# A change to a kernel

A Trainium2 kernel in raw Bass. Each change is traced through the code before it is run; then its result is given, and at the end why.

## The inputs

From the reference program:

~~~python
D_MODEL = 1024
BATCH = 1
SEQ = 256
DEPTH = 1
MEM_LEN = 256
NSA_HEAD_DIM = 64
NSA_WIDTH = D_MODEL // 2
NSA_HEADS = NSA_WIDTH // NSA_HEAD_DIM
NSA_KV_GROUPS = 2
NSA_Q_PER_KV = NSA_HEADS // NSA_KV_GROUPS
CMP_BLOCK = 32
CMP_STRIDE = 16
CMP_HIDDEN = 2 * NSA_HEAD_DIM
SLC_BLOCK = 64
SLC_TOPN = 16
SLC_QBLOCK = 64
WIN = 512
WIN_QBLOCK = 128
FORCE_SCORE = 1e4
HG_DK = 128
HG_DV = HG_DK
HG_HEADS = (D_MODEL - NSA_WIDTH) // HG_DK
HG_CHUNK = 64
XA_HEADS = 4
XA_HEAD_DIM = D_MODEL // XA_HEADS
PEER_HEADS = 8
PEER_NKEYS = 128
PEER_N_EXPERTS = PEER_NKEYS * PEER_NKEYS
PEER_DKEY = 128
PEER_TOPK = 16
PEER_TOKEN_BLOCK = 128
IN_SPLITS = (NSA_WIDTH,) + (NSA_KV_GROUPS * NSA_HEAD_DIM,) * 6 + (NSA_HEADS * 3,) + (HG_HEADS * HG_DK, HG_HEADS * HG_DK, HG_HEADS * HG_DV, HG_HEADS * HG_DV)
IN_COLS = sum(IN_SPLITS)
LN_EPS = 1e-5
NEG_INF = -1e30
DEEPNORM_ALPHA = (2.0 * DEPTH) ** 0.25
DEEPNORM_BETA = (8.0 * DEPTH) ** -0.25
_drawn_inputs = setup_inputs
def setup_inputs(seed: int = 0) -> dict:
    key = jax.random.key(seed)
    ks = jax.random.split(key, 18)
    def nrm(k, shape, scale):
        return jax.random.normal(k, shape, jnp.float32) * scale
    D = D_MODEL
    return {
        'x': nrm(ks[0], (BATCH, SEQ, D), 1.0),
        'mem': nrm(ks[1], (BATCH, MEM_LEN, D), 1.0),
        'w_in': nrm(ks[2], (DEPTH, D, IN_COLS), D ** -0.5),
        'cmp_pos': nrm(ks[3], (DEPTH, 2, CMP_BLOCK, NSA_HEAD_DIM), 0.1),
        'cmp_w1': nrm(ks[4], (DEPTH, 2, CMP_BLOCK * NSA_HEAD_DIM, CMP_HIDDEN), (CMP_BLOCK * NSA_HEAD_DIM) ** -0.5),
        'cmp_w2': nrm(ks[5], (DEPTH, 2, CMP_HIDDEN, NSA_HEAD_DIM), CMP_HIDDEN ** -0.5),
        'hgrn_lb_logits': nrm(ks[6], (DEPTH + 1, HG_HEADS, HG_DK), 0.5),
        'hgrn_norm_w': 1.0 + nrm(ks[7], (DEPTH, HG_HEADS, HG_DV), 0.02),
        'w_out': nrm(ks[8], (DEPTH, D, D), D ** -0.5 * DEEPNORM_BETA),
        'xa_wq': nrm(ks[9], (DEPTH, D, D), D ** -0.5),
        'xa_wkv': nrm(ks[10], (DEPTH, D, 2 * D), D ** -0.5),
        'xa_wo': nrm(ks[11], (DEPTH, D, D), D ** -0.5 * DEEPNORM_BETA),
        'peer_wq': nrm(ks[12], (DEPTH, D, PEER_HEADS * PEER_DKEY), D ** -0.5),
        'peer_subkeys': nrm(ks[13], (DEPTH, PEER_HEADS, 2, PEER_NKEYS, PEER_DKEY // 2), (PEER_DKEY // 2) ** -0.5),
        'peer_down': nrm(ks[14], (DEPTH, PEER_N_EXPERTS, D), D ** -0.5),
        'peer_up': nrm(ks[15], (DEPTH, PEER_N_EXPERTS, D), DEEPNORM_BETA),
        'ln_g': 1.0 + nrm(ks[16], (DEPTH, 3, D), 0.02),
        'ln_b': nrm(ks[17], (DEPTH, 3, D), 0.02),
    }
def setup_inputs(seed=0):
    import zlib
    import numpy as np
    out = dict(_drawn_inputs(seed))
    spreads = {}
    factors = {'hgrn_norm_w': 3.239}
    for name, (base, spread) in spreads.items():
        noise = np.random.default_rng([zlib.crc32(name.encode()), seed]).standard_normal(out[name].shape)
        drawn = base * np.exp(spread * noise) if base else spread * noise
        out[name] = jnp.asarray(drawn.astype(out[name].dtype))
    for name, factor in factors.items():
        out[name] = (out[name] * factor).astype(out[name].dtype)
    return out
~~~

## The kernel

This version passes the check below. Parts that the changes do not touch are left out, as marked.

~~~python
import numpy as np
import concourse.bass as bass
import concourse.mybir as mybir
FP32 = mybir.dt.float32
F32R = mybir.dt.float32r
BF16 = mybir.dt.bfloat16
U32 = mybir.dt.uint32
U16 = mybir.dt.uint16
ACT = mybir.ActivationFunctionType
ALU = mybir.AluOpType
AX = mybir.AxisListType
P = 128
D = 1024
S = 256
NT = S // P
KD = D // P
HD = 64
NH = 8
G = 2
REP = NH // G
CB, CS = 32, 16
NC = (S - CB) // CS + 1
HH = 4
XH = 4
PH = 8
TOPK = 16
NK = 128
E_TILES = NK * NK // P
# ... lines 29 to 34 left out
def plan():
    tiles, at, use = [], {}, 0
    for name, kind, count in RUNS:
        at[name] = len(tiles)
        for i in range(count):
# ... lines 40 to 42 left out
            else:
# ... lines 44 to 46 left out
                while k < KD:
                    m = min(per, KD - k)
                    tiles.append((name, kind, i, k, m, cols, k == 0, k + m == KD, use))
                    k += m
                use += NT
    return tiles, at, use
# ... lines 53 to 58 stand in the diff
    for name, kind, i, k0, m, cols, first, last, use in TILES:
        if first:
            v = int(name in VECTOR_READS)
            for _ in range(1 if kind == "T" else NT):
                count[v] += 1
                out.append((v, count[v]))
    return out, count
TAKEN, TAKEN_ALL = consumers()
# ... lines 67 to 111 left out
class Steps:
    def __init__(self, engine, semaphore):
        self.engine, self.semaphore, self.count = engine, semaphore, 0
    def __call__(self, instruction):
        instruction.then_inc(self.semaphore, 1)
        self.count += 1
    def wait(self):
        self.engine.wait_ge(self.semaphore, self.count)
def build(nc, a):
    from contextlib import ExitStack
    ctx = ExitStack()
    with ctx:
        base = -(-nc.sbuf_base // 32) * 32
        place = {"at": base}
        def sb(name, shape, dt=FP32, at=None):
            size = int(np.prod(shape[1:])) * {FP32: 4, F32R: 4, BF16: 2, U32: 4}[dt]
            size = -(-size // 32) * 32
            where = place["at"] if at is None else at
            if at is None:
                place["at"] += size
            return nc.alloc_sbuf_tensor_at(name, shape, dt, offset=where)
        def ps(name, shape, dt=FP32):
            return ctx.enter_context(nc.psum_tensor(name, shape, dt))
        def sem(name):
# ... lines 136 to 149 stand in the diff
        score_at = R_at + (E_TILES - 14) * S * 4
        route_s = sb("route_s", [P, PH * NT, 2 * NK], at=score_at)
# ... lines 152 to 159 stand in the diff
        unit_c = sb("unit_c", [P, 2, TOPK, TOPK])
        unit_m = sb("unit_m", [P, 2, TOPK])
        unit_i = sb("unit_i", [P, 2, TOPK], U32)
        unit_if = sb("unit_if", [P, 2, TOPK])
        unit_t = sb("unit_t", [P, TOPK])
        unit_p = sb("unit_p", [P, TOPK], U32)
        unit_ab = sb("unit_ab", [P, 2, TOPK], U32)
        unit_abf = sb("unit_abf", [P, 2, TOPK])
# ... lines 168 to 183 stand in the diff
        xk_at = place["at"]
        xk = sb("xk", [P, KD, S])
        xT = sb("xT", [P, KD, S], at=xk_at)
        xq_at = place["at"]
# ... lines 188 to 228 left out
        QF = sb("QF", [P, HH, S])
        KB = sb("KB", [P, HH, S])
# ... lines 231 to 249 left out
        rstd2 = sb("rstd2", [P, NT, HH], at=route_at + 256)
        psG = [ps(f"psG{i}", [P, 512]) for i in range(2)]
        psS = ps("psS", [P, 1024])
# ... lines 253 to 264 stand in the diff
        took = (act_took, dve_took)
        blocks_ready, hidden_done, hidden_out, tanh_done, gelu_ready = (
            sem("blocks_ready"), sem("hidden_done"), sem("hidden_out"), sem("tanh_done"), sem("gelu_ready"))
        cmp_done, cmp_out = sem("cmp_done"), sem("cmp_out")
        s_done, max_done, exp_done, turned, probsT_ready, pv_done, combined = (
            sem("s_done"), sem("max_done"), sem("exp_done"), sem("turned"), sem("probsT_ready"),
            sem("pv_done"), sem("combined"))
        lb_exp, lb_max = sem("lb_exp"), sem("lb_max")
        att_zero, decay_ready, level_done, level_merged, factors_ready = (
            sem("att_zero"), sem("decay_ready"), sem("level_done"), sem("level_merged"), sem("factors_ready"))
        off_ready, read_done, read_out_ready, var_ready, std_ready, rec_ready = (
            sem("off_ready"), sem("read_done"), sem("read_out_ready"), sem("var_ready"), sem("std_ready"),
            sem("rec_ready"))
        turn_done, turn_hi, turn_lo = sem("turn_done"), sem("turn_hi"), sem("turn_lo")
        norm_ready = sem("norm_ready")
        score_done, score_out = sem("score_done"), sem("score_out")
# ... lines 281 to 290 stand in the diff
            if u < len(UNITS):
                b, g, t = UNITS[u]
                return b, g, t, REP, P * (t + 1)
            if u < XU:
                return 2, 0, u - len(UNITS), NH, NC
            return 3, 0, u - XU, XH, S
        @block.sync
# ... lines 298 to 319 stand in the diff
            sp.wait_ge(out_done, 16 * NT)
        @block.gpsimd
        def _(pool):
            for dst, name in ((pos, "pos"), (w1, "w1"), (w2, "w2")):
                pool.dma_start(dst[:], a[name]).then_inc(comp_in, 16)
            for dst, name in ((ident, "ident"), (identb, "identb"), (iota, "iota"), (causal, "causal"),
                              (cmp_mask, "cmp_mask"), (cmp_any, "cmp_any")):
                pool.dma_start(dst[:], a[name]).then_inc(const_in, 16)
            pool.dma_start(lb[:, 0:2, :], a["lb"]).then_inc(rec_in, 16)
            pool.dma_start(norm_w[:], a["norm_w"].broadcast_to([P, 512])).then_inc(rec_in, 16)
            for i, name in enumerate(("ln_g", "ln_b")):
                pool.dma_start(ln_gb[:, i, :], a[name][0:1, :].broadcast_to([P, D])).then_inc(ln_in, 16)
            pool.memset(att[:], 0.0).then_inc(att_zero, 1)
            pool.wait_ge(act_took, 2)
            for g in range(G):
                for par in range(2):
                    pool.dma_start(kcp[par * HD:(par + 1) * HD, :, g, 0:S - par],
                                   kvc[g * HD:(g + 1) * HD, :, par:S]).then_inc(shift_in, 16)
            pool.wait_ge(hidden_done, 1)
            pool.dma_start(level_mask[:], a["level_mask"]).then_inc(mask_in, 16)
            pool.dma_start(x_tok[:], a["x_tok"]).then_inc(xtok_in, 16)
            pool.wait_ge(norm_ready, NT)
            for i, name in enumerate(("ln_g", "ln_b")):
# ... lines 343 to 382 stand in the diff
                    return
                act.wait_ge(tile_used, n + 1)
                if kind == "T":
                    src = psG[use % 2][:, 0:S]
                    if name == "hf":
                        act.activation(Fa[:, i * S:(i + 1) * S], src, ACT.Tanh, scale=0.5).then_inc(act_took, 1)
# ... lines 389 to 391 left out
                    dst = {"kc": kvc[:, 0, :], "vc": kvc[:, 1, :], "ks": kT[0][:], "kw": kT[1][:],
# ... lines 393 to 396 left out
                for t in range(NT):
                    src = psG[(use + t) % 2]
# ... lines 399 to 408 left out
            def exp_unit(u):
# ... lines 410 to 418 left out
                for r in range(heads):
                    last = act.activation(probs[:, r * S:r * S + keys], psS[:, r * S:r * S + keys], ACT.Exp,
# ... lines 421 to 423 left out
            def take_probsT(u):
# ... lines 425 to 428 left out
                if b == 2:
                    act.activation(probsT[0:NC, 0:NH * P], psT[0:NC, 0:NH * P], ACT.Copy).then_inc(probsT_ready, 1)
                else:
                    w = heads * P * (keys // P)
                    act.activation(probsT[:, 0:w], psT[:, 0:w], ACT.Copy).then_inc(probsT_ready, 1)
            act.wait_ge(x_in, 16)
            act.activation(o_hi[:], xT[:], ACT.Copy).then_inc(split_hi, 1)
            for n in range(DEPTH):
# ... lines 437 to 439 left out
            for what, i in ORDER:
                if what == "gemm":
# ... lines 442 to 448 stand in the diff
                        act.activation(b_hi[:], memT[:], ACT.Copy).then_inc(split_hi, 1)
                elif what == "gelu":
                    act.wait_ge(hidden_done, 1)
                    act.activation(hx[:], psM[:, 0:2 * G * NC], ACT.Copy).then_inc(hidden_out, 1)
                    act.wait_ge(hidden_out, 2)
                    act.activation(hy[:], hy[:], ACT.Tanh, scale=(2 / np.pi) ** 0.5).then_inc(tanh_done, 1)
                elif what == "compressed":
                    act.wait_ge(cmp_done, 1)
                    act.activation(kcmp[:], psM[:, 128:128 + NC], ACT.Copy)
                    act.activation(vcmp[:], psM[0:NC, 256:256 + P], ACT.Copy).then_inc(cmp_out, 1)
# ... lines 459 to 475 left out
                elif what == "turn":
                    t = i % 2
                    dst = o_hi if i // 2 % 2 == 0 else b_hi
                    act.wait_ge(turn_done, i + 1)
                    act.activation(dst[:, :, t * P:(t + 1) * P],
                                   (psS, psT)[t][:].rearrange("p (k c) -> p k c", c=P), ACT.Copy).then_inc(turn_hi, 1)
# ... lines 482 to 516 stand in the diff
        @block.vector
        def _(dve):
            step = Steps(dve, dve_step)
            def rest(n):
# ... lines 521 to 534 stand in the diff
                if not last:
                    return
                src, dst = (x_tok, x1) if name == "wo" else (x1, x2)
                if name == "wo" and i == 0:
                    dve.wait_ge(xtok_in, 16)
                dve.wait_ge(tile_used, n + 1)
# ... lines 541 to 642 left out
            for what, i in ORDER:
# ... lines 644 to 742 left out
                elif what == "turn":
                    t = i % 2
                    dst, rounded = (o_lo, o_hi) if i // 2 % 2 == 0 else (b_lo, b_hi)
# ... lines 746 to 750 left out
                elif what == "norm":
                    w, t = i
                    step.wait()
# ... lines 754 to 756 left out
            PER = 27
            dve.wait_ge(subk_in, 32)
            dve.wait_ge(score_out, PH * NT)
# ... lines 760 to 775 stand in the diff
                    did(dve.max_index(out_i[:, 0:8], out_v[:, 0:8], values))
                    did(dve.match_replace(spare, out_v[:, 0:8], values, LOWEST))
                    mine()
# ... lines 779 to 834 stand in the diff
            step(dve.reciprocal(gate_z[:], gate_z[:]))
# ... lines 836 to 862 stand in the diff
                    dve.wait_ge(tile_used, j + (N1 + E_TILES - 3))
                dve.tensor_tensor(a_lo[slot][:], H[:, bass.ds(j, 1), :].rearrange("p a t -> p (a t)"),
# ... lines 865 to 874 stand in the diff
                    z = x2[:, t, c * 512:(c + 1) * 512]
                    step(dve.scalar_tensor_tensor(out=z, in0=z, scalar=ALPHA,
                                                  in1=(psS, psT)[t][:, c * 512:(c + 1) * 512],
                                                  op0=ALU.mult, op1=ALU.add))
                    step.wait()
                    step(dve.bn_stats(stats2[:, t, c, :], z))
                step.wait()
# ... lines 882 to 884 left out
        def _(pe):
# ... lines 886 to 889 left out
            def gemm(n):
                name, kind, i, k0, m, cols, first, last, use = TILES[n]
                act_hi_t, act_lo_t = (b_hi, b_lo) if name in ("mk", "mv", "xq", "pq") else (o_hi, o_lo)
                pe.wait_ge(lo_done, n + 1)
# ... lines 894 to 897 left out
                if first:
                    for u in range(use, use + (1 if kind == "T" else NT)):
                        if u >= 2:
                            v, count = TAKEN[u - 2]
                            pe.wait_ge(took[v], count)
# ... lines 903 to 909 stand in the diff
                else:
                    for t in range(NT):
                        for kk in range(m):
# ... lines 913 to 919 stand in the diff
                b, g, t, heads, keys = unit(u)
                if u == 0:
                    pe.wait_ge(const_in, 16 * 6)
                    pe.wait_ge(act_took, TAKEN[TILES[AT["vg"]][8] + 1][1])
                if b == 2:
                    pe.wait_ge(cmp_out, 1)
                    pe.wait_ge(exp_done, u)
                    for h in range(NH):
                        at = h // REP * HD
                        col = h // REP * 512 + h % REP * 16
                        mm = pe.matmul(psS[:, col:col + NC], qT[at:at + HD, h % REP, t * P:(t + 1) * P],
# ... lines 931 to 935 left out
                if b == 3:
# ... lines 937 to 939 left out
                    for h in range(XH):
                        for kk in range(2):
                            mm = pe.matmul(psS[:, h * S:(h + 1) * S], xq[:, 2 * h + kk, t * P:(t + 1) * P],
# ... lines 943 to 999 left out
            for what, i in ORDER:
# ... lines 1001 to 1054 left out
                elif what == "turn":
# ... lines 1056 to 1068 left out
                    for k in range(KD):
                        if i < 2:
                            src = (o_acc if k < 4 else oh)[:, t, k % 4 * P:(k % 4 + 1) * P]
                        else:
                            src = (x1, xo, x2)[i // 2 - 1][:, t, k * P:(k + 1) * P]
                        mm = pe.transpose((psS, psT)[t][:, k * P:(k + 1) * P], src, ident[:])
# ... lines 1075 to 1078 left out
            for u in range(PH * NT):
# ... lines 1080 to 1082 left out
                mm = pe.matmul((psO, psS)[u % 4 // 2][:, u % 2 * 512:u % 2 * 512 + S], qryT[:, h, t * P:(t + 1) * P], subk[:, h, :],
                               start=True, stop=True)
                mm.then_inc(score_done, 1)
            def down(j, i, first):
                n = j + N1
                s = (N1 + i) % DEPTH
                pe.wait_ge(lo_done, n + 1)
                if not first:
                    pe.wait_ge(h_out, j - 1)
                wh = hi[s][:].rearrange("p (k c) -> p k c", c=P)
                wl = lo[s][:].rearrange("p (k c) -> p k c", c=P)
                for k in range(KD):
# ... lines 1095 to 1128 stand in the diff
                s = (N1 + i) % DEPTH
                for t in range(NT):
                    cut = slice(t * P, (t + 1) * P)
                    for left, right, st, sp in ((a_hi[i], hi[s], start, False), (a_hi[i], lo[s], False, False),
                                                (a_lo[i], hi[s], False, stop)):
                        for c in range(2):
# ... lines 1135 to 1143 stand in the diff
                up(E_TILES - 4 + i, i, False, i == 3)
def tile_of(w):
    return w.reshape(KD, P, P).transpose(1, 0, 2).reshape(P, D)
def stream(w_in, w_out, xa_wq, xa_wkv, xa_wo, peer_wq):
    cuts = np.cumsum([512] + [P] * 6 + [24] + [512] * 4)
    qa, kc, vc, ks, vs, kw, vw, ga, qb, fb, ib, gb = np.split(w_in, cuts[:-1], axis=1)
# ... lines 1150 to 1154 left out
    for n, (name, kind, i, k0, m, cols, first, last, use) in enumerate(TILES):
# ... lines 1156 to 1161 left out
def constants():
    bf = np.dtype("bfloat16")
    i = np.arange(P)
    s, t = i[:, None], i[None, :]
    masks = np.zeros((P, 8, P), np.float32)
    masks[:, 0] = s == t
    for j in range(1, 8):
        masks[:, j] = (((s ^ t) >> (j - 1)) == 1) & (t > s)
# ... lines 1170 to 1176 stand in the diff
            "cmp_any": valid.any(-1).astype(np.float32),
            "level_mask": masks.astype(bf)}
def kernel(x, mem, w_in, cmp_pos, cmp_w1, cmp_w2, hgrn_lb_logits, hgrn_norm_w, w_out,
# ... lines 1180 to 1212 left out
~~~

## The check

Each version is built for the chip and then run in the instruction-level simulator with its race detector on. The run must end, and the outputs must be finite and agree with the reference within bounds. A version can fail by a data race, a semaphore race, a deadlock, NaN or inf, wrong values, a read of memory that it has not written, or a refusal by the build. The simulator fills memory that was never written with NaN and refuses most reads of bytes that still belong to an earlier tile.

## Change 1, to the kernel above

~~~diff
--- before.py
+++ after.py
@@ -53,6 +53,8 @@
 TILES, AT, USES = plan()
 N1 = len(TILES)
 DEPTH = 4
+EARLY = 8
+HALF = E_TILES // 2
 VECTOR_READS = ("wo", "xo")
 def consumers():
     count, out = [0, 0], []
@@ -136,14 +138,19 @@
             return ctx.enter_context(nc.semaphore(name))
         ident = sb("ident", [P, P])
         identb = sb("identb", [P, P], BF16)
-        iota = sb("iota", [P, P], BF16)
+        iota = sb("iota", [P, P])
         x2 = sb("x2", [P, NT, D])
         B_at = place["at"]
         b_hi = sb("b_hi", [P, KD, S], F32R)
         b_lo = sb("b_lo", [P, KD, S], F32R)
-        raw = [sb(f"raw{i}", [P, D]) for i in range(2)]
         hi = [sb(f"hi{i}", [P, D], F32R) for i in range(DEPTH)]
-        lo = [sb(f"lo{i}", [P, D], F32R) for i in range(DEPTH)]
+        raw, lo = [], []
+        def raw_slot(i):
+            at = place["at"]
+            raw.append(sb(f"raw{i}", [P, D]))
+            lo.append(sb(f"lo{i}", [P, D], F32R, at=at))
+        for i in range(DEPTH):
+            raw_slot(i)
         R_at = place["at"]
         H = sb("H", [P, E_TILES, S])
         late_at = place["at"]
@@ -152,8 +159,9 @@
         place["at"] = late_at + 2 * 1024
         chosen = sb("chosen", [P, 2, PH * NT, TOPK])
         chosen_s = sb("chosen_s", [P, PH * NT, TOPK])
+        i1T = sb("i1T", [P, S])
         i2T = sb("i2T", [P, S])
-        igT = sb("igT", [P, S, 2])
+        gT = sb("gT", [P, S])
         route_at = place["at"]
         unit_s = sb("unit_s", [P, 2, NK])
         unit_w = sb("unit_w", [P, 2, NK])
@@ -168,16 +176,15 @@
         iota16 = sb("iota16", [P, TOPK])
         gate_z = sb("gate_z", [P, PH * NT], at=route_at)
         hold_v = sb("hold_v", [P, 8])
-        hold_p = sb("hold_p", [P, 8])
-        ig_now = [sb(f"ig_now{i}", [P, 4, 2]) for i in range(2)]
+        one2 = [sb(f"one2_{i}", [P, 4, NK]) for i in range(2)]
+        one1 = [sb(f"one1_{i}", [P, 4, HALF]) for i in range(2)]
         assert place["at"] <= nc.sbuf_usable_end, place["at"] - nc.sbuf_usable_end
-        one2 = [sb(f"one2_{i}", [P, 4, NK], at=B_at + 2048 * i) for i in range(2)]
-        one1 = [sb(f"one1_{i}", [P, 4, NK], at=B_at + 4096 + 2048 * i) for i in range(2)]
         ln_last = sb("ln_last", [P, 2, D], at=B_at)
         a_hi = [sb(f"act_hi{i}", [P, S], F32R, at=B_at + 8192 + 1024 * i) for i in range(4)]
         a_lo = [sb(f"act_lo{i}", [P, S], F32R, at=B_at + 12288 + 1024 * i) for i in range(4)]
         place["at"] = R_at
-        raw += [sb(f"raw{i}", [P, D]) for i in (2, 3)]
+        for i in range(DEPTH, EARLY):
+            raw_slot(i)
         o_hi = sb("o_hi", [P, KD, S], F32R)
         o_lo = sb("o_lo", [P, KD, S], F32R)
         ln_gb = sb("ln_gb", [P, 2, D])
@@ -253,12 +260,12 @@
         psT = ps("psT", [P, 1024])
         psO = ps("psO", [P, 1024])
         psM = psO[:, 512:1024]
-        raw_in = [sem(f"raw_in{i}") for i in range(4)]
-        table_in = [sem(f"table_in{i}") for i in range(2)]
+        raw_in = [sem(f"raw_in{i}") for i in range(EARLY)]
+        table_in = [sem(f"table_in{i}") for i in range(DEPTH)]
         hi_done, lo_done, tile_used = sem("hi_done"), sem("lo_done"), sem("tile_used")
         x_in, mem_in, const_in, comp_in = sem("x_in"), sem("mem_in"), sem("const_in"), sem("comp_in")
         rec_in, xtok_in, subk_in, ln_in = sem("rec_in"), sem("xtok_in"), sem("subk_in"), sem("ln_in")
-        shift_in, out_done, hold_ready = sem("shift_in"), sem("out_done"), sem("hold_ready")
+        shift_in, out_done = sem("shift_in"), sem("out_done")
         mask_in = sem("mask_in")
         split_hi, split_lo = sem("split_hi"), sem("split_lo")
         act_took, dve_took = sem("act_took"), sem("dve_took")
@@ -281,10 +288,9 @@
         h_out, routed = sem("h_out"), sem("routed")
         shifted, gate_exp, gate_ready, index_done, index_out = (
             sem("shifted"), sem("gate_exp"), sem("gate_ready"), sem("index_done"), sem("index_out"))
-        one2_ready, one1_ready, gates_done, gated = (
-            sem("one2_ready"), sem("one1_ready"), sem("gates_done"), sem("gated"))
+        one_ready, gates_done, gated = sem("one_ready"), sem("gates_done"), sem("gated")
         act_hi, act_lo = sem("act_hi"), sem("act_lo")
-        act_step, dve_step, pool_step = sem("act_step"), sem("dve_step"), sem("pool_step")
+        dve_step = sem("dve_step")
         block = ctx.enter_context(nc.Block())
         XU = len(UNITS) + NT
         def unit(u):
@@ -298,22 +304,20 @@
         def _(sp):
             sp.dma_start(xT[:], a["xT"]).then_inc(x_in, 16)
             for n in range(N1):
-                if n >= 4:
-                    sp.wait_ge(lo_done, n - 3)
-                sp.dma_start(raw[n % 4][:], a["w_stream"][n]).then_inc(raw_in[n % 4], 16)
+                if n >= EARLY:
+                    sp.wait_ge(tile_used, n - EARLY + 1)
+                sp.dma_start(raw[n % EARLY][:], a["w_stream"][n]).then_inc(raw_in[n % EARLY], 16)
                 if n == 3:
                     sp.dma_start(memT[:], a["memT"]).then_inc(mem_in, 16)
-            for j in range(2):
-                sp.wait_ge(lo_done, N1 + j - 1)
-                sp.dma_start(raw[j][:], a["down"][j]).then_inc(table_in[j], 16)
-            with sp.Fori(1, E_TILES // 2) as it:
-                for i in range(2):
-                    sp.wait_ge(lo_done, it * 2 + (N1 + i - 1))
-                    sp.dma_start(raw[i][:], a["down"][it * 2 + i]).then_inc(table_in[i], 16)
-            with sp.Fori(0, E_TILES // 2) as it:
-                for i in range(2):
-                    sp.wait_ge(lo_done, it * 2 + (N1 + E_TILES + i - 1))
-                    sp.dma_start(raw[i][:], a["up"][it * 2 + i]).then_inc(table_in[i], 16)
+            def table(name, j, i, used):
+                sp.wait_ge(tile_used, used)
+                sp.dma_start(raw[(N1 + i) % DEPTH][:], a[name][j]).then_inc(table_in[i], 16)
+            with sp.Fori(0, E_TILES // DEPTH) as it:
+                for i in range(DEPTH):
+                    table("down", it * DEPTH + i, i, it * DEPTH + (N1 + i - DEPTH + 1))
+            with sp.Fori(0, E_TILES // DEPTH) as it:
+                for i in range(DEPTH):
+                    table("up", it * DEPTH + i, i, it * DEPTH + (N1 + E_TILES + i - DEPTH + 1))
             for t in range(NT):
                 sp.wait_ge(norm_ready, 2 * NT + t + 1)
                 sp.dma_start(a["out"][t * P:(t + 1) * P, :], x2[:, t, :]).then_inc(out_done, 16)
@@ -343,40 +347,21 @@
                 pool.dma_start(ln_gb[:, i, :], a[name][1:2, :].broadcast_to([P, D])).then_inc(ln_in, 16)
             pool.dma_start(subk[:], a["subk"]).then_inc(subk_in, 16)
             pool.dma_start(iota16[:], a["iota16"]).then_inc(subk_in, 16)
-            pool.memset(hold_p[:], 0.0).then_inc(hold_ready, 1)
-            pool.wait_ge(hold_ready, 1)
-            pool.wait_ge(index_out, 3)
-            step = Steps(pool, pool_step)
-            def group(g, slot, first):
-                pool.tensor_copy(ig_now[slot][:], igT[:, bass.ds(g * 4, 4), :]).then_inc(pool_step, 1)
-                pool.wait_ge(pool_step, g + 1)
-                if not first:
-                    pool.wait_ge(gates_done, g - 1)
-                pool.tensor_tensor(hold_p[:, 0:1], hold_p[:, 1:2], hold_p[:, 1:2], ALU.add)
-                for i in range(4):
-                    last = pool.tensor_scalar(one1[slot][:, i, :], iota[:], ig_now[slot][:, i, 0:1],
-                                              ig_now[slot][:, i, 1:2], ALU.is_equal, ALU.mult)
-                last.then_inc(one1_ready, 1)
-            for i in range(2):
-                group(i, i, True)
-            with pool.Fori(1, S // 8) as it:
-                for i in range(2):
-                    group(it * 2 + i, i, False)
-            pool.wait_ge(gates_done, S // 4)
+            pool.wait_ge(h_out, E_TILES)
             for i, name in enumerate(("ln_g", "ln_b")):
                 pool.dma_start(ln_last[:, i, :], a[name][2:3, :].broadcast_to([P, D])).then_inc(ln_in, 16)
         @block.scalar
         def _(act):
-            step = Steps(act, act_step)
             def split(n):
-                act.wait_ge(raw_in[n % 4], 16 * (n // 4 + 1))
+                act.wait_ge(raw_in[n % EARLY], 16 * (n // EARLY + 1))
                 if n >= DEPTH:
                     act.wait_ge(tile_used, n - DEPTH + 1)
-                act.activation(hi[n % DEPTH][:], raw[n % 4][:], ACT.Copy).then_inc(hi_done, 1)
+                act.activation(hi[n % DEPTH][:], raw[n % EARLY][:], ACT.Copy).then_inc(hi_done, 1)
             def split_table(n, i, arrived):
-                act.wait_ge(table_in[i % 2], arrived)
+                s = (N1 + i) % DEPTH
+                act.wait_ge(table_in[i % DEPTH], arrived)
                 act.wait_ge(tile_used, n - DEPTH + 1)
-                act.activation(hi[(N1 + i) % DEPTH][:], raw[i % 2][:], ACT.Copy).then_inc(hi_done, 1)
+                act.activation(hi[s][:], raw[s][:], ACT.Copy).then_inc(hi_done, 1)
             def take(n):
                 name, kind, i, k0, m, cols, first, last, use = TILES[n]
                 if not last or name in VECTOR_READS:
@@ -442,7 +427,7 @@
                     if i + DEPTH < N1:
                         split(i + DEPTH)
                     else:
-                        split_table(i + DEPTH, i + DEPTH - N1, 16 * ((i + DEPTH - N1) // 2 + 1))
+                        split_table(i + DEPTH, i + DEPTH - N1, 16 * ((i + DEPTH - N1) // DEPTH + 1))
                     take(i)
                     if i == AT["hq"]:
                         act.wait_ge(mem_in, 16)
@@ -482,35 +467,43 @@
             for u in range(PH * NT):
                 act.wait_ge(score_done, u + 1)
                 act.activation(route_s[:, u, :], (psO, psS)[u % 4 // 2][:, u % 2 * 512:u % 2 * 512 + S], ACT.Copy).then_inc(score_out, 1)
-            def activations(it):
+            def activations(j, i):
+                split_table(j + (N1 + DEPTH), i, (j + (DEPTH - i)) * (16 // DEPTH) + 16)
+                act.activation(H[:, bass.ds(j, 1), :].rearrange("p a t -> p (a t)"), psG[i % 2][:, 0:S],
+                               ACT.Gelu).then_inc(h_out, 1)
+            with act.Fori(0, HALF // 8) as it:
                 for i in range(8):
-                    j = it * 8 + i
-                    split_table(j + (N1 + DEPTH), i + DEPTH, it * 64 + 16 * ((i + DEPTH) // 2 + 1))
-                    act.activation(H[:, bass.ds(j, 1), :].rearrange("p a t -> p (a t)"), psG[i % 2][:, 0:S],
-                                   ACT.Gelu).then_inc(h_out, 1)
-            with act.Fori(0, E_TILES // 8 - 2) as it:
-                activations(it)
-            with act.Fori(E_TILES // 8 - 2, E_TILES // 8) as it:
-                act.wait_ge(routed, it)
-                activations(it)
+                    activations(it * 8 + i, i % DEPTH)
             act.wait_ge(shifted, 1)
             act.activation(chosen_s[:], chosen_s[:], ACT.Exp).then_inc(gate_exp, 1)
+            for i in range(2):
+                activations(HALF + i, i)
+            act.wait_ge(index_done, 3)
             for q in range(3):
-                act.wait_ge(index_done, 3)
-                dst = (igT[:, :, 0], i2T[:], igT[:, :, 1])[q]
-                act.activation(dst, psO[:, q * S:(q + 1) * S], ACT.Copy).then_inc(index_out, 1)
+                act.activation((i1T, i2T, gT)[q][:], psO[:, q * S:(q + 1) * S], ACT.Copy).then_inc(index_out, 1)
+            for i in range(2, 4):
+                activations(HALF + i, i)
+            with act.Fori(HALF // 4 + 1, E_TILES // 4) as it:
+                for i in range(4):
+                    activations(it * 4 + i, i)
             def round_act(j, slot, first=False):
                 if not first:
                     act.wait_ge(tile_used, j + (N1 + E_TILES - 3))
                 act.activation(a_hi[slot][:], H[:, bass.ds(j, 1), :].rearrange("p a t -> p (a t)"), ACT.Copy)\
                     .then_inc(act_hi, 1)
+            def ahead(j, i):
+                split_table(j + (N1 + E_TILES), i, (j + (E_TILES - i)) * (16 // DEPTH) + 16)
+                round_act(j, i)
             act.wait_ge(gated, S // 4)
             for i in range(4):
                 round_act(i, i, True)
-            with act.Fori(0, E_TILES // 4 - 1) as it:
+            with act.Fori(1, HALF // 4) as it:
                 for i in range(4):
-                    round_act(it * 4 + (i + 4), i)
-                    split_table(it * 4 + (N1 + E_TILES + 4 + i), i, it * 32 + 16 * (E_TILES // 2 + (i + 4) // 2 + 1))
+                    ahead(it * 4 + i, i)
+            act.wait_ge(gated, S // 2)
+            with act.Fori(HALF // 4, E_TILES // 4) as it:
+                for i in range(4):
+                    ahead(it * 4 + i, i)
             for t in range(NT):
                 act.wait_ge(var_ready, 2 + 2 * NT + t)
                 act.activation(std2[:, t, 0:1], mv2[:, t, 1:2], ACT.Sqrt).then_inc(std_ready, 1)
@@ -521,14 +514,13 @@
                 dve.wait_ge(hi_done, n + 1)
                 if n >= DEPTH:
                     dve.wait_ge(tile_used, n - DEPTH + 1)
-                src = raw[n % 4] if n < N1 else raw[(n - N1) % 2]
-                dve.tensor_tensor(lo[n % DEPTH][:], src[:], hi[n % DEPTH][:].bitcast(FP32), ALU.subtract)\
+                s = n % (EARLY if n < N1 else DEPTH)
+                dve.tensor_tensor(lo[s][:], raw[s][:], hi[n % DEPTH][:].bitcast(FP32), ALU.subtract)\
                     .then_inc(lo_done, 1)
             def rest_table(n, i):
                 dve.wait_ge(hi_done, n + 1)
-                dve.wait_ge(tile_used, n - DEPTH + 1)
                 s = (N1 + i) % DEPTH
-                dve.tensor_tensor(lo[s][:], raw[i % 2][:], hi[s][:].bitcast(FP32), ALU.subtract)\
+                dve.tensor_tensor(lo[s][:], raw[s][:], hi[s][:].bitcast(FP32), ALU.subtract)\
                     .then_inc(lo_done, 1)
             def add_residual(n):
                 name, kind, i, k0, m, cols, first, last, use = TILES[n]
@@ -760,16 +752,16 @@
             step(dve.memset(hold_v[:], 0.0))
             step.wait()
             c0 = step.count
-            with dve.Fori(0, E_TILES // 8) as it:
+            with dve.Fori(0, HALF // 8) as it:
                 mark = {"n": 0}
                 def did(instruction):
                     instruction.then_inc(dve_step, 1)
                     mark["n"] += 1
                 def mine():
-                    dve.wait_ge(dve_step, it * PER + (c0 + mark["n"]))
+                    dve.wait_ge(dve_step, it * (2 * PER) + (c0 + mark["n"]))
                     dve.tensor_copy(hold_v[:, 0:1], hold_v[:, 1:2])
                 def ahead(i):
-                    rest_table(it * 8 + (N1 + DEPTH + i), i + DEPTH)
+                    rest_table(it * 8 + (N1 + DEPTH + i), i)
                 def best(values, spare, out_v, out_i):
                     did(dve.max(out_v[:, 0:8], values))
                     mine()
@@ -779,56 +771,56 @@
                     did(dve.max(out_v[:, 8:16], spare))
                     mine()
                     did(dve.max_index(out_i[:, 8:16], out_v[:, 8:16], spare))
-                ahead(0)
-                did(dve.tensor_copy(unit_s[:].rearrange("p c n -> p (c n)"),
-                                    route_s[:, bass.ds(it, 1), :].rearrange("p a n -> p (a n)")))
-                mine()
-                best(unit_s[:, 0, :], unit_w[:, 0, :], unit_m[:, 0, :], unit_i[:, 0, :])
-                ahead(1)
-                best(unit_s[:, 1, :], unit_w[:, 1, :], unit_m[:, 1, :], unit_i[:, 1, :])
-                mine()
-                did(dve.tensor_copy(unit_if[:], unit_i[:]))
-                ahead(2)
-                cand = unit_c[:, 0, :, :]
-                did(dve.tensor_tensor(cand, unit_m[:, 0, :].unsqueeze(2).broadcast_to([P, TOPK, TOPK]),
-                                      unit_m[:, 1, :].unsqueeze(1).broadcast_to([P, TOPK, TOPK]), ALU.add))
-                mine()
-                best(cand.rearrange("p a b -> p (a b)"), unit_w[:].rearrange("p c n -> p (c n)"),
-                     unit_t[:], unit_p[:])
-                ahead(3)
-                mine()
-                did(dve.tensor_copy(chosen_s[:, bass.ds(it, 1), :].rearrange("p a k -> p (a k)"), unit_t[:]))
-                did(dve.tensor_scalar(unit_ab[:, 0, :], unit_p[:], 4, None, ALU.logical_shift_right))
-                did(dve.tensor_scalar(unit_ab[:, 1, :], unit_p[:], 15, None, ALU.bitwise_and))
-                mine()
-                did(dve.tensor_copy(unit_abf[:], unit_ab[:]))
-                mine()
-                ahead(4)
-                did(dve.tensor_tensor(unit_c[:].rearrange("p c k a -> p (c k) a"),
-                                      iota16[:].unsqueeze(1).broadcast_to([P, 2 * TOPK, TOPK]),
-                                      unit_abf[:].rearrange("p c k -> p (c k)").unsqueeze(2)
-                                      .broadcast_to([P, 2 * TOPK, TOPK]), ALU.is_equal))
-                mine()
-                ahead(5)
-                for c in range(2):
-                    did(dve.tensor_tensor(unit_c[:, c, :, :], unit_c[:, c, :, :],
-                                          unit_if[:, c, :].unsqueeze(1).broadcast_to([P, TOPK, TOPK]), ALU.mult))
-                mine()
-                ahead(6)
-                did(dve.tensor_reduce(chosen[:, 0, bass.ds(it, 1), :].rearrange("p a k -> p (a k)"),
-                                      unit_c[:, 0, :, :], AX.X, ALU.add))
-                did(dve.tensor_reduce(chosen[:, 1, bass.ds(it, 1), :].rearrange("p a k -> p (a k)"),
-                                      unit_c[:, 1, :, :], AX.X, ALU.add))
-                mine()
-                assert mark["n"] == PER, mark
-                dve.tensor_copy(unit_t[:, 0:1], unit_t[:, 1:2]).then_inc(routed, 1)
-                ahead(7)
-            step.count = c0 + PER * (E_TILES // 8)
-            dve.wait_ge(routed, E_TILES // 8)
+                def route(r):
+                    u = it * 2 + r
+                    ahead(4 * r)
+                    did(dve.tensor_copy(unit_s[:].rearrange("p c n -> p (c n)"),
+                                        route_s[:, bass.ds(u, 1), :].rearrange("p a n -> p (a n)")))
+                    mine()
+                    best(unit_s[:, 0, :], unit_w[:, 0, :], unit_m[:, 0, :], unit_i[:, 0, :])
+                    best(unit_s[:, 1, :], unit_w[:, 1, :], unit_m[:, 1, :], unit_i[:, 1, :])
+                    ahead(4 * r + 1)
+                    mine()
+                    did(dve.tensor_copy(unit_if[:], unit_i[:]))
+                    cand = unit_c[:, 0, :, :]
+                    did(dve.tensor_tensor(cand, unit_m[:, 0, :].unsqueeze(2).broadcast_to([P, TOPK, TOPK]),
+                                          unit_m[:, 1, :].unsqueeze(1).broadcast_to([P, TOPK, TOPK]), ALU.add))
+                    mine()
+                    best(cand.rearrange("p a b -> p (a b)"), unit_w[:].rearrange("p c n -> p (c n)"),
+                         unit_t[:], unit_p[:])
+                    ahead(4 * r + 2)
+                    mine()
+                    did(dve.tensor_copy(chosen_s[:, bass.ds(u, 1), :].rearrange("p a k -> p (a k)"), unit_t[:]))
+                    did(dve.tensor_scalar(unit_ab[:, 0, :], unit_p[:], 4, None, ALU.logical_shift_right))
+                    did(dve.tensor_scalar(unit_ab[:, 1, :], unit_p[:], 15, None, ALU.bitwise_and))
+                    mine()
+                    did(dve.tensor_copy(unit_abf[:], unit_ab[:]))
+                    mine()
+                    did(dve.tensor_tensor(unit_c[:].rearrange("p c k a -> p (c k) a"),
+                                          iota16[:].unsqueeze(1).broadcast_to([P, 2 * TOPK, TOPK]),
+                                          unit_abf[:].rearrange("p c k -> p (c k)").unsqueeze(2)
+                                          .broadcast_to([P, 2 * TOPK, TOPK]), ALU.is_equal))
+                    mine()
+                    ahead(4 * r + 3)
+                    for c in range(2):
+                        did(dve.tensor_tensor(unit_c[:, c, :, :], unit_c[:, c, :, :],
+                                              unit_if[:, c, :].unsqueeze(1).broadcast_to([P, TOPK, TOPK]), ALU.mult))
+                    mine()
+                    did(dve.tensor_reduce(chosen[:, 0, bass.ds(u, 1), :].rearrange("p a k -> p (a k)"),
+                                          unit_c[:, 0, :, :], AX.X, ALU.add))
+                    did(dve.tensor_reduce(chosen[:, 1, bass.ds(u, 1), :].rearrange("p a k -> p (a k)"),
+                                          unit_c[:, 1, :, :], AX.X, ALU.add))
+                    mine()
+                route(0)
+                route(1)
+                assert mark["n"] == 2 * PER, mark
+            step.count = c0 + PER * PH * NT
+            step.wait()
             step(dve.tensor_copy(gate_z[:], chosen_s[:, :, 0]))
             step.wait()
             dve.tensor_tensor(chosen_s[:], chosen_s[:], gate_z[:].unsqueeze(2).broadcast_to([P, PH * NT, TOPK]),
                               ALU.subtract).then_inc(shifted, 1)
+            rest_table(N1 + HALF + DEPTH, 0)
             dve.wait_ge(gate_exp, 1)
             step(dve.tensor_reduce(gate_z[:], chosen_s[:], AX.X, ALU.add))
             step.wait()
@@ -836,27 +828,38 @@
             step.wait()
             dve.tensor_tensor(chosen_s[:], chosen_s[:], gate_z[:].unsqueeze(2).broadcast_to([P, PH * NT, TOPK]),
                               ALU.mult).then_inc(gate_ready, 1)
-            def one_hot(g, slot, first):
+            for i in range(1, 4):
+                rest_table(N1 + HALF + DEPTH + i, i)
+            def one_hot(g, slot, half, first=False):
                 if not first:
                     dve.wait_ge(gates_done, g - 1)
                 for i in range(4):
-                    last = dve.tensor_scalar(one2[slot][:, i, :], iota[:], i2T[:, bass.ds(g * 4 + i, 1)], None,
-                                             ALU.is_equal)
-                last.then_inc(one2_ready, 1)
-            def apply_gates(g, slot):
+                    t = g * 4 + (i - half * S)
+                    dve.tensor_scalar(one2[slot][:, i, :], iota[:], i2T[:, bass.ds(t, 1)], None, ALU.is_equal)
+                    last = dve.tensor_scalar(one1[slot][:, i, :], iota[:, half * HALF:(half + 1) * HALF],
+                                             i1T[:, bass.ds(t, 1)], gT[:, bass.ds(t, 1)], ALU.is_equal, ALU.mult)
+                last.then_inc(one_ready, 1)
+            def apply_gates(g, slot, half):
                 dve.wait_ge(gates_done, g + 1)
-                h = H[:, :, bass.ds(g * 4, 4)].rearrange("p j t -> p t j")
-                dve.tensor_tensor(h, psG[slot][:].rearrange("p (t j) -> p t j", j=NK), h, ALU.mult)\
-                    .then_inc(gated, 1)
+                h = H[:, half * HALF:(half + 1) * HALF, bass.ds(g * 4 - half * S, 4)].rearrange("p j t -> p t j")
+                dve.tensor_tensor(h, psO[:, slot * 512:slot * 512 + 4 * HALF].rearrange("p (t j) -> p t j", j=HALF),
+                                  h, ALU.mult).then_inc(gated, 1)
             dve.wait_ge(index_out, 3)
-            one_hot(0, 0, True)
-            one_hot(1, 1, True)
-            apply_gates(0, 0)
-            with dve.Fori(0, S // 8 - 1) as it:
-                for i in range(2):
-                    one_hot(it * 2 + (2 + i), i, False)
-                    apply_gates(it * 2 + (1 + i), 1 - i)
-            apply_gates(S // 4 - 1, 1)
+            one_hot(0, 0, 0, True)
+            for i in range(4):
+                rest_table(N1 + HALF + 2 * DEPTH + i, i)
+                one_hot(i + 1, (i + 1) % 2, 0, i == 0)
+                if i == 0:
+                    dve.wait_ge(h_out, HALF)
+                apply_gates(i, i % 2, 0)
+            with dve.Fori(1, HALF // 4 - 1) as it:
+                for i in range(4):
+                    rest_table(it * 4 + (N1 + HALF + 2 * DEPTH + i), i)
+                    one_hot(it * 4 + (i + 1), (i + 1) % 2, 0)
+                    apply_gates(it * 4 + i, i % 2, 0)
+            for g in range(S // 4 - 4, S // 4):
+                one_hot(g + 1, (g + 1) % 2, int(g + 1 == S // 4))
+                apply_gates(g, g % 2, 0)
             def rest_act(j, slot, first=False):
                 dve.wait_ge(act_hi, j + 1)
                 if not first:
@@ -865,10 +868,23 @@
                                   a_hi[slot][:].bitcast(FP32), ALU.subtract).then_inc(act_lo, 1)
             for i in range(4):
                 rest_act(i, i, True)
-            with dve.Fori(0, E_TILES // 4 - 1) as it:
+            dve.wait_ge(h_out, E_TILES)
+            with dve.Fori(1, HALF // 4) as it:
                 for i in range(4):
-                    rest_act(it * 4 + (i + 4), i)
-                    rest_table(it * 4 + (N1 + E_TILES + 4 + i), i)
+                    j = it * 4 + i
+                    rest_act(j, i)
+                    rest_table(j + (N1 + E_TILES), i)
+                    one_hot(j + (HALF - 3), (i + 1) % 2, 1)
+                    apply_gates(j + (HALF - 4), i % 2, 1)
+            for g in range(S // 2 - 4, S // 2):
+                if g + 1 < S // 2:
+                    one_hot(g + 1, (g + 1) % 2, 1)
+                apply_gates(g, g % 2, 1)
+            with dve.Fori(HALF // 4, E_TILES // 4) as it:
+                for i in range(4):
+                    j = it * 4 + i
+                    rest_act(j, i)
+                    rest_table(j + (N1 + E_TILES), i)
             dve.wait_ge(tile_used, N1 + 2 * E_TILES)
             for t in range(NT):
                 for c in range(2):
@@ -903,7 +919,7 @@
                 s = n % DEPTH
                 if kind == "T":
                     wh = hi[s][:].rearrange("p (k c) -> p k c", c=P)
-                    wl = lo[s][:].rearrange("p (k c) -> p k c", c=P)
+                    wl = lo[n % EARLY][:].rearrange("p (k c) -> p k c", c=P)
                     for k in range(KD):
                         mm = three(psG[use % 2][:, 0:S], wh[:, k, :], wl[:, k, :], act_hi_t[:, k, :],
                                    act_lo_t[:, k, :], k == 0, k == KD - 1)
@@ -913,7 +929,7 @@
                             cut = slice(kk * cols, (kk + 1) * cols)
                             k = k0 + kk
                             mm = three(psG[(use + t) % 2][:, 0:cols], act_hi_t[:, k, t * P:(t + 1) * P],
-                                       act_lo_t[:, k, t * P:(t + 1) * P], hi[s][:, cut], lo[s][:, cut],
+                                       act_lo_t[:, k, t * P:(t + 1) * P], hi[s][:, cut], lo[n % EARLY][:, cut],
                                        k == 0, k == KD - 1)
                 mm.then_inc(tile_used, 1)
             def scores(u):
@@ -1095,34 +1111,41 @@
                     mm = three(psG[i % 2][:, 0:S], wh[:, k, :], wl[:, k, :], b_hi[:, k, :], b_lo[:, k, :],
                                k == 0, k == KD - 1)
                 mm.then_inc(tile_used, 1)
-            for j in range(4):
-                down(j, j, j < 2)
-            with pe.Fori(1, E_TILES // 4) as it:
-                for i in range(4):
-                    down(it * 4 + i, i, False)
-            pe.wait_ge(gate_ready, 1)
-            pe.wait_ge(score_out, PH * NT)
-            for q in range(3):
-                for t in range(NT):
-                    src = (chosen[:, 0], chosen[:, 1], chosen_s[:])[q]
-                    mm = pe.transpose(psO[:, q * S + t * P:q * S + (t + 1) * P],
-                                      src[:, t * PH:(t + 1) * PH, :].rearrange("p h k -> p (h k)"), ident[:])
-                mm.then_inc(index_done, 1)
-            def gates(g, slot, first):
-                pe.wait_ge(one2_ready, g + 1)
-                pe.wait_ge(one1_ready, g + 1)
+            def gates(g, slot, first=False):
+                pe.wait_ge(one_ready, g + 1)
                 if not first:
                     pe.wait_ge(gated, g - 1)
                 for i in range(4):
-                    mm = pe.matmul(psG[slot][:, i * NK:(i + 1) * NK], one2[slot][:, i, :], one1[slot][:, i, :],
-                                   start=True, stop=True)
+                    mm = pe.matmul(psO[:, slot * 512 + i * HALF:slot * 512 + (i + 1) * HALF], one2[slot][:, i, :],
+                                   one1[slot][:, i, :], start=True, stop=True)
                 mm.then_inc(gates_done, 1)
-            pe.wait_ge(h_out, E_TILES)
-            for i in range(2):
-                gates(i, i, True)
-            with pe.Fori(1, S // 8) as it:
-                for i in range(2):
-                    gates(it * 2 + i, i, False)
+            for j in range(4):
+                down(j, j, j < 2)
+            with pe.Fori(1, HALF // 4) as it:
+                for i in range(4):
+                    down(it * 4 + i, i, False)
+            for i in range(4):
+                down(HALF + i, i, False)
+                if i == 1:
+                    pe.wait_ge(gate_ready, 1)
+                    pe.wait_ge(score_out, PH * NT)
+                    for q in range(3):
+                        for t in range(NT):
+                            src = (chosen[:, 0], chosen[:, 1], chosen_s[:])[q]
+                            mm = pe.transpose(psO[:, q * S + t * P:q * S + (t + 1) * P],
+                                              src[:, t * PH:(t + 1) * PH, :].rearrange("p h k -> p (h k)"), ident[:])
+                        mm.then_inc(index_done, 1)
+            for i in range(4):
+                down(HALF + 4 + i, i, False)
+                if i == 0:
+                    pe.wait_ge(index_out, 3)
+                gates(i, i % 2, i < 2)
+            with pe.Fori(1, HALF // 4 - 1) as it:
+                for i in range(4):
+                    down(it * 4 + (HALF + 4 + i), i, False)
+                    gates(it * 4 + i, i % 2)
+            for g in range(S // 4 - 4, S // 4):
+                gates(g, g % 2)
             def up(j, i, start, stop):
                 pe.wait_ge(lo_done, j + (N1 + E_TILES + 1))
                 pe.wait_ge(act_lo, j + 1)
@@ -1135,9 +1158,21 @@
                             mm = pe.matmul((psS, psT)[t][:, c * 512:(c + 1) * 512], left[:, cut],
                                            right[:, c * 512:(c + 1) * 512], start=st, stop=sp)
                 mm.then_inc(tile_used, 1)
+            def round_of(it):
+                for i in range(4):
+                    up(it * 4 + i, i, False, False)
+                    gates(it * 4 + (HALF + i), i % 2)
             for i in range(4):
                 up(i, i, i == 0, False)
-            with pe.Fori(1, E_TILES // 4 - 1) as it:
+                gates(HALF + i, i % 2)
+            with pe.Fori(1, HALF // 4 - 1) as it:
+                round_of(it)
+            for i in range(4):
+                if i < 2:
+                    gates(S // 2 - 4 + 2 * i, 0)
+                    gates(S // 2 - 3 + 2 * i, 1)
+                up(HALF - 4 + i, i, False, False)
+            with pe.Fori(HALF // 4, E_TILES // 4 - 1) as it:
                 for i in range(4):
                     up(it * 4 + i, i, False, False)
             for i in range(4):
@@ -1170,7 +1205,7 @@
     tok = (np.arange(NT)[None, :] * P + i[:, None])
     valid = (np.arange(NC) * CS + CB - 1)[None, None, :] <= tok[:, :, None]
     return {"ident": np.eye(P, dtype=np.float32), "identb": np.eye(P).astype(bf),
-            "iota": np.broadcast_to(i, (P, P)).astype(bf),
+            "iota": np.broadcast_to(i, (P, P)).astype(np.float32),
             "iota16": np.broadcast_to(np.arange(TOPK), (P, TOPK)).astype(np.float32),
             "causal": np.where(t > s, -1e30, 0.0).astype(bf),
             "cmp_mask": np.where(valid, 0.0, -1e30).astype(np.float32),
~~~

### Trace

1. The hunks, in order.
- Constants: `EARLY = 8`, `HALF = 64`.
- `iota` becomes fp32. `raw[i]` and `lo[i]` share an address, four pairs before `R_at`. `igT` becomes `i1T` and `gT`. `one2`/`one1` move from `B_at` to the late area. Four more pairs go at `R_at`.
- Semaphores: eight `raw_in`, four `table_in`; `one_ready` replaces two; the hold, act and pool step semaphores go.
- SP: loads wait on `tile_used`. Pool: its one-hot work goes, and `ln_last` waits for `h_out` 128.
- ACT: new slots, and `activations`/`ahead` are split into halves.
- DVE: `rest`, `rest_table`, two routes per trip, one-hots and gating in halves.
- PE: `lo[n % EARLY]`, gates in psO, interleaved with `down` and `up`. Host `iota` is fp32.

2. Space. Before `R_at`: two raws go (-8192), `iota` gains 256. Late area: `i1T + i2T + gT` is 3072 bytes, as `i2T + igT` was. `hold_p` and `ig_now` go (-96); `one2` adds 4096 and `one1` 2048. The late end moves by -7936 + 6048 = -1888 bytes, so the printed assert still holds. The R chain gains 8192 in raws, so its absolute end moves by +256. Its remaining tensors are left out. Relative to `route_s`, `iota16` and `route_at`, that chain slides up 8 KiB; whether a live tensor now meets one of them cannot be seen.

3. In-place split. Does `lo[s]` overwrite raw before ACT has read it? `rest` waits `hi_done >= n+1`, which ACT raises on reading `raw[n % EARLY]`. The subtract has identical input and output patterns, and the Trainium skill page on VectorE gives fp32 `tensor_tensor` no two-port mode, so no second half runs ahead. Closed.

4. Reloading a slot. SP waits `tile_used >= n - 7`, so for n=8 gemm 0 has finished with `lo[0]`. Table tile j goes to `(N1+j) % 4` after `tile_used >= N1+j-3`. Any stream tile in that physical slot is congruent mod 4 and below N1+j, hence at most N1+j-4: finished. The `tile_used` wait removed from `rest_table` is carried by SP, the DMA, `table_in`, ACT and `hi_done`.

5. `table_in` counts. ACT at j=0, i=0 asks (0+4)*4+16 = 32, the second load (tile 4). At j=13, i=1: 16*4+16 = 80, the fifth load (tile 17, 17//4+1 = 5). At j=127, i=3: 128*4+16 = 528, load 33, up tile 3. In `ahead` at j=4, i=0: 132*4+16 = 544, load 34, up tile 4. The last, j=127: 252*4+16 = 1024, load 64. Each slot has one load in flight, so no wait is met by a mixture.

6. Routing. One route has 1 + 15 + 1 + 1 + 3 + 1 + 1 + 2 + 2 = 27 instructions, agreeing with `PER`. Eight trips of 54 give 432 = 27*16, which the new `step.count` adds to `c0`. Every read of a new value follows `mine()`; the route ends in one, so the next unit's overwrite of `unit_s` is ordered. `chosen` is complete before `gate_ready`.

7. H over `route_s`. `route_s` starts at tile 114 of H. The `routed` wait is gone; can Gelu overwrite unread scores? ACT's first loop reaches only j=63, then `act.wait_ge(shifted, 1)`, raised after `step.wait()` at all 432 steps. Closed.

8. Around the middle. DVE's loop finishes residual tiles 4..67; hi for 67 needs down 63, available. After `shifted`, DVE waits for hi of 68: ACT does Exp, then `activations(64)`, needing down 64, whose lo is ready. DVE raises `gate_ready`; PE after down 65 transposes; ACT after 65 waits `index_done` 3, copies, and continues with 66. PE's downs 66 and 67 need `h_out` 65 and 66. Down 66 passes on 65; ACT then splits 70 and raises 67. DVE's 69..71 follow. No cycle.

9. First half gating. DVE does one-hots 0, 1..4, 5..60, 61..64 and applies 0..63. PE does downs 68..71 with gates 0..3, then 72..127 with 4..59, then gates 60..63. At trip 0 DVE's tile 72 needs down 68, issued before gates 0. A middle trip, it=7, i=2: tile 102 needs down 98, and PE has down 98 before gates 30. Residuals end at 14*4+75 = 131, up tile 3. One-hot g+1 waits `gates_done >= g`, freeing its slot; gates g waits `gated >= g-1`.

10. psO. The index transposes use columns 0..767, and `pe.wait_ge(index_out, 3)` precedes gates 0. Each slot is a bank with 256 columns written. Four `start=True` products write disjoint columns and nothing accumulates, so cleared bits do no harm, by the Trainium skill page on PSUM. DVE reads the bank only after `gates_done`, and PE rewrites it after `gated`; Gelu uses psG and `up` uses psS/psT. No bank conflict is found.

11. Operands. `one1` takes `i1T` and `gT` columns, both fp32 pointer scalars, so of the same dtype, as the VectorE page requires. ACT writes both before `index_out` 3. For g=64, half 1, t = 256-256+i = i, and `iota[:, 64:128]` supplies block indices 64..127. `apply_gates` has one PSUM input and updates H in place; `h_out` 64 and then 128 cover the halves.

12. Second half. ACT rounds tiles 0..3 after `gated` 64. PE: up 0, gates 64 (one-hot 64 already made), up 1, gates 65. DVE at j=4 needs up 0, then makes one-hot 65 and applies 64: available. At j=63 it makes 124 and applies 123; PE has done up 59 and gates 123, and now does 124, 125, up 60, 126, 127, ups 61..63. DVE's tail makes 125..127 and applies 124..127. ACT waits `gated` 128 before rounding tile 64, so no ungated value is rounded.

13. The b buffers. `a_hi` lies on `b_lo`; its first write follows `gated` 64, whose gates follow down 127, and ACT has itself waited for that tile. `ln_last` covers exactly `b_hi` and waits `h_out` 128, after the last down. `one2` no longer lies there, so dropping the Pool's final `gates_done` wait exposes nothing.

14. Weighing. No fault was met in the printed lines. The riskiest new access is `lo` over `raw`, closed by `sp.wait_ge(tile_used, n - EARLY + 1)` and the `hi_done` wait. The residual doubt is the unseen placement of the shifted R chain. The forecast is a pass.

Verdict before the run: it passes the check (chance of passing: 77 in 100).

### Result

The version passed the check.

## Why change 1 passed

A near version failed with a data race:

~~~text
RaceCondition: Single-core race (core 0)
READ(lo0_60) without proper synchronization with prior op WRITE(raw0_59) that updates raw_in0 to 32, but this READ only waited on raw_in0 >= 16. The prior op is SDMA packets on HWDGE queue of SP (qSPDynamicHW) engines 0,1,2,3,4,5,6,7,8,9,10,11,12,13,14,15 (#10 on engine 0).
Prior Instruction I-185 :  SP DMACopy wait:S[tile_used]>=1 out=[dt.float32@raw0_59_set:[[1024, 128], [1, 1024]]] in=[dt.float32@in_w_stream_set+1048576:[[1024, 128], [1, 1024]]] queue=qSPDynamicHW mode=Copy oob_is_err=True cce_op=AluOpType.bypass single_packet=False ant_dge_precooked=True  update:S[raw_in0]+=16
[cut]
~~~

From that version to this one:

~~~diff
--- before.py
+++ after.py
@@ -920,5 +920,5 @@
                 if kind == "T":
                     wh = hi[s][:].rearrange("p (k c) -> p k c", c=P)
-                    wl = lo[s][:].rearrange("p (k c) -> p k c", c=P)
+                    wl = lo[n % EARLY][:].rearrange("p (k c) -> p k c", c=P)
                     for k in range(KD):
                         mm = three(psG[use % 2][:, 0:S], wh[:, k, :], wl[:, k, :], act_hi_t[:, k, :],
@@ -930,5 +930,5 @@
                             k = k0 + kk
                             mm = three(psG[(use + t) % 2][:, 0:cols], act_hi_t[:, k, t * P:(t + 1) * P],
-                                       act_lo_t[:, k, t * P:(t + 1) * P], hi[s][:, cut], lo[s][:, cut],
+                                       act_lo_t[:, k, t * P:(t + 1) * P], hi[s][:, cut], lo[n % EARLY][:, cut],
                                        k == 0, k == KD - 1)
                 mm.then_inc(tile_used, 1)
~~~

The easiest place to break was the slot number of `lo`. It now shares bytes with `raw`, and the stream rotates eight of them (`EARLY`) while `hi` rotates four (`DEPTH`). DVE writes `lo[s]` with `s = n % (EARLY if n < N1 else DEPTH)`, and `gemm` reads `lo[n % EARLY]`. The same slot is refilled only after `sp.wait_ge(tile_used, n - EARLY + 1)`, so tile 8 enters slot 0 once gemm 0 has finished, and gemm 4 uses slot 4.

The near version read `lo[s]` in `gemm` with `s = n % DEPTH`. Gemm 4 would then read slot 0. The message's write comes from offset 1048576 = 8 × 131072, which is tile 8; it waits `tile_used>=1` and raises `raw_in0` to 32. The printed part does not name the reading instruction; it is likely a product of gemm 4, since only PE reads `lo`. Nothing orders that read with the refill, and the slot would not hold tile 4's remainder either.

The deciding rule comes from the code, and the message shows its breach: the reader must index the slot that the refill's wait protects. In the earlier passing kernel `lo` had its own four buffers that no DMA wrote, so `lo[s]` was right there.

The trace in hindsight. The forecast was right. The deciding step is 4, with 3: "for n=8 gemm 0 has finished with `lo[0]`" is the release that the near version broke. It holds only because PE reads `lo[n % EARLY]`, which step 1 lists but no step traces for a tile such as 4; the last step closes the access by the SP wait and `hi_done` alone. The recounted figures hold: 27 instructions per route, 432 steps, loads 33, 34 and 64, and -1888 bytes. Step 2 left the shifted R chain open because its lines are left out; the result settles that doubt for the simulator only, and no chip run is shown.

To carry over. When a buffer is overlaid on a DMA landing slot and its rotation depth changes, check that every writer and reader of it uses the new modulus, trying a tile number where the old and new moduli differ (here 4), against the wait that frees the slot.
